# Routing-list buffers and trip structure of the expert loop in the mixture-of-experts phase

A Trainium2 kernel in raw Bass, reviewed for correctness before it was run.

## The reference

~~~python
import math
import jax, jax.numpy as jnp
from jax import lax
import numpy as np
D_MODEL = 1024
BATCH = 1
SEQ = 1024
DEPTH = 1
DEC_BATCH = 1
DEC_SEQ = 64
PAST_LEN = 256
CHUNK = 64
QBLOCK = 128
ROPE_THETA = 500000.0
MLA_HEADS = 8
MLA_NOPE = 64
MLA_ROPE = 32
MLA_V = 64
MLA_Q_RANK = 256
MLA_KV_RANK = 256
MLA_SCALE = (MLA_NOPE + MLA_ROPE) ** -0.5
DIFF_HEADS = 4
DIFF_D = 64
DIFF_V = 2 * DIFF_D
DIFF_ROT = DIFF_D // 4
DIFF_SCALE = DIFF_D ** -0.5
MIX_WIDTH = MLA_HEADS * MLA_V + DIFF_HEADS * DIFF_V
IN_SPLITS = (MLA_Q_RANK,
             MLA_Q_RANK + MLA_KV_RANK,
             MLA_Q_RANK + MLA_KV_RANK + MLA_ROPE,
             MLA_Q_RANK + MLA_KV_RANK + MLA_ROPE + DIFF_HEADS * 2 * DIFF_D,
             MLA_Q_RANK + MLA_KV_RANK + MLA_ROPE + 2 * DIFF_HEADS * 2 * DIFF_D)
IN_COLS = MLA_Q_RANK + MLA_KV_RANK + MLA_ROPE + 2 * DIFF_HEADS * 2 * DIFF_D + DIFF_HEADS * DIFF_V
N_GROUPS = 4
EXP_PER_GROUP = 8
N_EXPERTS = N_GROUPS * EXP_PER_GROUP
TOP_K = 2
D_EXPERT = 256
ALPHA = (2.0 * DEPTH) ** 0.25
BETA = (8.0 * DEPTH) ** -0.25
EPS_LN = 1e-5
EPS_RMS = 1e-6
kernel_name = 'hymba_mla_diffattn_hmoe_deepnorm_step'
def layer_norm(x, g, b):
    xf = x.astype(jnp.float32)
    mu = jnp.mean(xf, -1, keepdims=True)
    var = jnp.mean(jnp.square(xf - mu), -1, keepdims=True)
    return ((xf - mu) * lax.rsqrt(var + EPS_LN) * g + b).astype(x.dtype)
def rms_norm(x, g):
    xf = x.astype(jnp.float32)
    return (xf * lax.rsqrt(jnp.mean(xf * xf, -1, keepdims=True) + EPS_RMS) * g).astype(x.dtype)
def rope(x, pos):
    r = x.shape[-1]
    inv = ROPE_THETA ** (-jnp.arange(0, r, 2, dtype=jnp.float32) / r)
    ang = pos.astype(jnp.float32)[:, None] * inv
    ang = ang.reshape(ang.shape[0], *([1] * (x.ndim - 3)), r // 2)
    cos, sin = jnp.cos(ang), jnp.sin(ang)
    x1 = x[..., : r // 2].astype(jnp.float32)
    x2 = x[..., r // 2:].astype(jnp.float32)
    return jnp.concatenate([x1 * cos - x2 * sin, x1 * sin + x2 * cos], -1).astype(x.dtype)
def partial_rope(x, pos):
    return jnp.concatenate([rope(x[..., :DIFF_ROT], pos), x[..., DIFF_ROT:]], -1)
def token_projections(x, pos, w_in, q_norm, w_uq, kv_norm):
    B, S, _ = x.shape
    z = jnp.einsum('bsd,dc->bsc', x, w_in)
    c_q, c_kv, k_r, dq, dk, dv = jnp.split(z, IN_SPLITS, axis=-1)
    q = jnp.einsum('bsr,rc->bsc', rms_norm(c_q, q_norm), w_uq).reshape(B, S, MLA_HEADS, MLA_NOPE + MLA_ROPE)
    q_nope = q[..., :MLA_NOPE]
    q_pe = rope(q[..., MLA_NOPE:], pos)
    ckv = rms_norm(c_kv, kv_norm)
    kpe = rope(k_r, pos)
    dq = partial_rope(dq.reshape(B, S, DIFF_HEADS, 2, DIFF_D), pos)
    dk = partial_rope(dk.reshape(B, S, DIFF_HEADS, 2, DIFF_D), pos)
    dv = dv.reshape(B, S, DIFF_HEADS, DIFF_V)
    return q_nope, q_pe, ckv, kpe, dq, dk, dv
def mla_expand(ckv, w_ukv):
    B, K, _ = ckv.shape
    kv = jnp.einsum('bkr,rc->bkc', ckv, w_ukv).reshape(B, K, MLA_HEADS, MLA_NOPE + MLA_V)
    return kv[..., :MLA_NOPE], kv[..., MLA_NOPE:]
def mla_core(q_nope, q_pe, k_nope, k_pe, v, mask):
    s = (jnp.einsum('bqhd,bkhd->bhqk', q_nope, k_nope)
         + jnp.einsum('bqhr,bkr->bhqk', q_pe, k_pe)).astype(jnp.float32) * MLA_SCALE
    if mask is not None:
        s = jnp.where(mask, s, -jnp.inf)
    p = jax.nn.softmax(s, axis=-1).astype(v.dtype)
    return jnp.einsum('bhqk,bkhd->bqhd', p, v)
def diff_core(q, k, v, lam, mask):
    s = jnp.einsum('bqhcd,bkhcd->bchqk', q, k).astype(jnp.float32) * DIFF_SCALE
    if mask is not None:
        s = jnp.where(mask, s, -jnp.inf)
    p = jax.nn.softmax(s, axis=-1)
    a = (p[:, 0] - lam * p[:, 1]).astype(v.dtype)
    return jnp.einsum('bhqk,bkhe->bqhe', a, v)
def diff_lambda(lq1, lk1, lq2, lk2, lam_init):
    f32 = jnp.float32
    return (jnp.exp(jnp.sum(lq1.astype(f32) * lk1.astype(f32)))
            - jnp.exp(jnp.sum(lq2.astype(f32) * lk2.astype(f32))) + lam_init)
def prompt_blocks(core, q_args):
    B, S = q_args[0].shape[:2]
    nblk = S // QBLOCK
    key_chunk = jnp.arange(S) // CHUNK
    def split(a):
        return jnp.moveaxis(a.reshape(B, nblk, QBLOCK, *a.shape[2:]), 1, 0)
    def body(args):
        i, qs = args
        q_chunk = (i * QBLOCK + jnp.arange(QBLOCK)) // CHUNK
        mask = key_chunk[None, :] <= q_chunk[:, None]
        return core(*qs, mask)
    out = lax.map(body, (jnp.arange(nblk), tuple(split(a) for a in q_args)))
    return jnp.moveaxis(out, 0, 1).reshape(B, S, *out.shape[3:])
def hier_moe(h, w_rg, b_rg, w_re, b_re, w_g, w_u, w_d):
    shp = h.shape
    t = h.reshape(-1, shp[-1])
    g_logit = (t @ w_rg + b_rg).astype(jnp.float32)
    g_prob = jax.nn.softmax(g_logit, axis=-1)
    g_idx = jnp.argmax(g_logit, axis=-1)
    g_w = jnp.take_along_axis(g_prob, g_idx[:, None], axis=-1)
    e_logit = (t @ w_re + b_re).astype(jnp.float32).reshape(-1, N_GROUPS, EXP_PER_GROUP)
    e_in = jnp.take_along_axis(e_logit, g_idx[:, None, None], axis=1)[:, 0]
    e_prob = jax.nn.softmax(e_in, axis=-1)
    top_p, top_i = lax.top_k(e_prob, TOP_K)
    top_p = top_p / jnp.sum(top_p, -1, keepdims=True)
    expert_id = g_idx[:, None] * EXP_PER_GROUP + top_i
    gate = jnp.einsum('tk,tke->te', g_w * top_p,
                      jax.nn.one_hot(expert_id, N_EXPERTS, dtype=jnp.float32)).astype(h.dtype)
    hid = jax.nn.silu(jnp.einsum('td,edf->tef', t, w_g)) * jnp.einsum('td,edf->tef', t, w_u)
    y = jnp.einsum('tef,efd->td', hid * gate[..., None], w_d)
    return y.reshape(shp)
def block_output(x, mla_o, diff_o, w_out, ln1_g, ln1_b, ln2_g, ln2_b,
                 w_rg, b_rg, w_re, b_re, w_g, w_u, w_d):
    B, S = x.shape[:2]
    merged = jnp.concatenate([mla_o.reshape(B, S, -1), diff_o.reshape(B, S, -1)], -1)
    a = jnp.einsum('bsm,md->bsd', merged, w_out)
    h = layer_norm(ALPHA * x + a, ln1_g, ln1_b)
    return layer_norm(ALPHA * h + hier_moe(h, w_rg, b_rg, w_re, b_re, w_g, w_u, w_d), ln2_g, ln2_b)
def setup_inputs(seed: int = 0) -> dict:
    key = jax.random.key(seed)
    ks = jax.random.split(key, 32)
    f32 = jnp.float32
    def nrm(k, shape, scale=1.0):
        return jax.random.normal(k, shape, f32) * scale
    in_col_scale = jnp.concatenate([jnp.ones((IN_COLS - DIFF_HEADS * DIFF_V,), f32),
                                    jnp.full((DIFF_HEADS * DIFF_V,), BETA, f32)])
    ukv_col_scale = jnp.tile(jnp.concatenate([jnp.ones((MLA_NOPE,), f32), jnp.full((MLA_V,), BETA, f32)]),
                             MLA_HEADS)
    return {
        'x_prompt': nrm(ks[0], (BATCH, SEQ, D_MODEL)),
        'x_sample': nrm(ks[1], (DEC_BATCH, DEC_SEQ, D_MODEL)),
        'cache_mla_ckv': nrm(ks[2], (DEPTH, DEC_BATCH, PAST_LEN, MLA_KV_RANK)),
        'cache_mla_kpe': nrm(ks[3], (DEPTH, DEC_BATCH, PAST_LEN, MLA_ROPE)),
        'cache_diff_k': nrm(ks[4], (DEPTH, DEC_BATCH, PAST_LEN, DIFF_HEADS, 2 * DIFF_D)),
        'cache_diff_v': nrm(ks[5], (DEPTH, DEC_BATCH, PAST_LEN, DIFF_HEADS, DIFF_V), BETA),
        'w_in': nrm(ks[6], (DEPTH, D_MODEL, IN_COLS), D_MODEL ** -0.5) * in_col_scale,
        'mla_q_norm': 1.0 + nrm(ks[7], (DEPTH, MLA_Q_RANK), 0.02),
        'mla_w_uq': nrm(ks[8], (DEPTH, MLA_Q_RANK, MLA_HEADS * (MLA_NOPE + MLA_ROPE)), MLA_Q_RANK ** -0.5),
        'mla_kv_norm': 1.0 + nrm(ks[9], (DEPTH, MLA_KV_RANK), 0.02),
        'mla_w_ukv': nrm(ks[10], (DEPTH, MLA_KV_RANK, MLA_HEADS * (MLA_NOPE + MLA_V)), MLA_KV_RANK ** -0.5) * ukv_col_scale,
        'diff_lambda_q1': nrm(ks[11], (DEPTH, DIFF_D), 0.1),
        'diff_lambda_k1': nrm(ks[12], (DEPTH, DIFF_D), 0.1),
        'diff_lambda_q2': nrm(ks[13], (DEPTH, DIFF_D), 0.1),
        'diff_lambda_k2': nrm(ks[14], (DEPTH, DIFF_D), 0.1),
        'diff_subln': 1.0 + nrm(ks[15], (DEPTH, DIFF_V), 0.02),
        'w_out': nrm(ks[16], (DEPTH, MIX_WIDTH, D_MODEL), MIX_WIDTH ** -0.5 * BETA),
        'ln1_g': 1.0 + nrm(ks[17], (DEPTH, D_MODEL), 0.02),
        'ln1_b': nrm(ks[18], (DEPTH, D_MODEL), 0.02),
        'ln2_g': 1.0 + nrm(ks[19], (DEPTH, D_MODEL), 0.02),
        'ln2_b': nrm(ks[20], (DEPTH, D_MODEL), 0.02),
        'w_route_group': nrm(ks[21], (DEPTH, D_MODEL, N_GROUPS), D_MODEL ** -0.5),
        'b_route_group': nrm(ks[22], (DEPTH, N_GROUPS), 0.01),
        'w_route_expert': nrm(ks[23], (DEPTH, D_MODEL, N_EXPERTS), D_MODEL ** -0.5),
        'b_route_expert': nrm(ks[24], (DEPTH, N_EXPERTS), 0.01),
        'w_exp_gate': nrm(ks[25], (DEPTH, N_EXPERTS, D_MODEL, D_EXPERT), D_MODEL ** -0.5 * BETA),
        'w_exp_up': nrm(ks[26], (DEPTH, N_EXPERTS, D_MODEL, D_EXPERT), D_MODEL ** -0.5 * BETA),
        'w_exp_down': nrm(ks[27], (DEPTH, N_EXPERTS, D_EXPERT, D_MODEL), D_EXPERT ** -0.5 * BETA),
    }
def reference(x_prompt, x_sample, cache_mla_ckv, cache_mla_kpe, cache_diff_k, cache_diff_v,
              w_in, mla_q_norm, mla_w_uq, mla_kv_norm, mla_w_ukv,
              diff_lambda_q1, diff_lambda_k1, diff_lambda_q2, diff_lambda_k2, diff_subln,
              w_out, ln1_g, ln1_b, ln2_g, ln2_b,
              w_route_group, b_route_group, w_route_expert, b_route_expert,
              w_exp_gate, w_exp_up, w_exp_down):
    pos_p = jnp.arange(SEQ)
    pos_s = PAST_LEN + jnp.arange(x_sample.shape[1])
    hp, hs = x_prompt, x_sample
    ckv_p_l, kpe_p_l, dk_p_l, dv_p_l = [], [], [], []
    ckv_s_l, kpe_s_l, dk_s_l, dv_s_l = [], [], [], []
    for l in range(DEPTH):
        lam_init = 0.8 - 0.6 * math.exp(-0.3 * l)
        lam = diff_lambda(diff_lambda_q1[l], diff_lambda_k1[l], diff_lambda_q2[l], diff_lambda_k2[l], lam_init)
        out_args = (w_out[l], ln1_g[l], ln1_b[l], ln2_g[l], ln2_b[l],
                    w_route_group[l], b_route_group[l], w_route_expert[l], b_route_expert[l],
                    w_exp_gate[l], w_exp_up[l], w_exp_down[l])
        qn, qp, ckv, kpe, dq, dk, dv = token_projections(hp, pos_p, w_in[l], mla_q_norm[l], mla_w_uq[l], mla_kv_norm[l])
        kn, vm = mla_expand(ckv, mla_w_ukv[l])
        mla_o = prompt_blocks(lambda a, b_, m: mla_core(a, b_, kn, kpe, vm, m), (qn, qp))
        diff_o = prompt_blocks(lambda a, m: diff_core(a, dk, dv, lam, m), (dq,))
        diff_o = rms_norm(diff_o, diff_subln[l]) * (1.0 - lam_init)
        ckv_p_l.append(ckv)
        kpe_p_l.append(kpe)
        dk_p_l.append(dk.reshape(*dk.shape[:3], 2 * DIFF_D))
        dv_p_l.append(dv)
        hp = block_output(hp, mla_o, diff_o, *out_args)
        qn_s, qp_s, ckv_s, kpe_s, dq_s, dk_s, dv_s = token_projections(hs, pos_s, w_in[l], mla_q_norm[l], mla_w_uq[l], mla_kv_norm[l])
        ckv_all = jnp.concatenate([cache_mla_ckv[l], ckv_s], axis=1)
        kpe_all = jnp.concatenate([cache_mla_kpe[l], kpe_s], axis=1)
        kn_all, vm_all = mla_expand(ckv_all, mla_w_ukv[l])
        mla_o_s = mla_core(qn_s, qp_s, kn_all, kpe_all, vm_all, None)
        past_k = cache_diff_k[l]
        dk_all = jnp.concatenate([past_k.reshape(*past_k.shape[:3], 2, DIFF_D), dk_s], axis=1)
        dv_all = jnp.concatenate([cache_diff_v[l], dv_s], axis=1)
        diff_o_s = rms_norm(diff_core(dq_s, dk_all, dv_all, lam, None), diff_subln[l]) * (1.0 - lam_init)
        ckv_s_l.append(ckv_s)
        kpe_s_l.append(kpe_s)
        dk_s_l.append(dk_s.reshape(*dk_s.shape[:3], 2 * DIFF_D))
        dv_s_l.append(dv_s)
        hs = block_output(hs, mla_o_s, diff_o_s, *out_args)
    return (hp, hs,
            jnp.stack(ckv_p_l), jnp.stack(kpe_p_l), jnp.stack(dk_p_l), jnp.stack(dv_p_l),
            jnp.stack(ckv_s_l), jnp.stack(kpe_s_l), jnp.stack(dk_s_l), jnp.stack(dv_s_l))
_drawn_inputs = setup_inputs
def setup_inputs(seed=0):
    import zlib
    import numpy as np
    out = dict(_drawn_inputs(seed))
    spreads = {}
    factors = {'cache_mla_ckv': 3.377,
     'cache_mla_kpe': 6.285,
     'mla_q_norm': 8.0,
     'mla_w_uq': 2.899,
     'mla_kv_norm': 2.714,
     'diff_lambda_k1': 3.471,
     'diff_lambda_q2': 3.296,
     'diff_lambda_k2': 4.925,
     'diff_subln': 8.0,
     'ln1_g': 2.767,
     'ln1_b': 2.847,
     'ln2_g': 8.051,
     'ln2_b': 8.373,
     'b_route_group': 8.0,
     'b_route_expert': 25.051}
    for name, (base, spread) in spreads.items():
        noise = np.random.default_rng([zlib.crc32(name.encode()), seed]).standard_normal(out[name].shape)
        drawn = base * np.exp(spread * noise) if base else spread * noise
        out[name] = __import__('jax').numpy.asarray(drawn.astype(out[name].dtype))
    for name, factor in factors.items():
        out[name] = (out[name] * factor).astype(out[name].dtype)
    return out
~~~

## The kernel before

This version passed the check below.

Parts that the change does not touch are left out, as marked.

~~~python
from contextlib import ExitStack
import concourse.bass as bass
import numpy as np
from concourse import mybir
F32 = mybir.dt.float32
U32 = mybir.dt.uint32
I32 = mybir.dt.int32
ALU = mybir.AluOpType
ACT = mybir.ActivationFunctionType
AX = mybir.AxisListType
P = 128
D = 1024
KD = D // P
SEQ, DEC, PAST = 1024, 64, 256
NT = SEQ // P
TOK = SEQ + DEC
KEYS = SEQ + PAST + DEC
QR = KVR = 256
ROPE = 32
NOPE = 64
HM, QD, VM = 8, NOPE + ROPE, 64
HD, DD, VD, ROT = 4, 64, 128, 16
IN_COLS = QR + KVR + ROPE + 3 * HD * 2 * DD
ZC = [(0, 512), (512, 32), (544, 512), (1056, 512), (1568, 512)]
MLA_SCALE = float(QD) ** -0.5
DIFF_SCALE = float(DD) ** -0.5
LAM_INIT = 0.8 - 0.6
ALPHA = 2.0 ** 0.25
EPS_LN, EPS_RMS = 1e-5, 1e-6
NG, EPG = 4, 8
NE = NG * EPG
FE = 256
NEG = -3.0e38
SLOTS = 4
SWEEPS = 9
PAD = 65535
C_ID, C_TRI, C_ONE, C_IOTA, C_DESC, C_TOK, C_HALF, C_THR = 0, 128, 256, 384, 416, 424, 433, 442
C_N = 450
ROPE_N = 2 * (ROPE // 2 + ROT // 2)
class Chain:
    def __init__(self, eng, sem):
        self.eng, self.sem, self.base, self.n = eng, sem, 0, 0
    def inc(self, ins):
        ins.then_inc(self.sem, 1)
        self.n += 1
    def wait(self):
        self.eng.wait_ge(self.sem, self.base + self.n)
    def __call__(self, ins):
        self.inc(ins)
# ... lines 50 to 56 left out
ORDER = [7, 6, 4, 8, 1, 0, 2, 3, 5]
BIG = [i for i in ORDER if 4 <= i < NT]
PAIR = 2 * len(ORDER)
MLA_TILES = HM * len(ORDER)
class Tile:
    def __init__(self, diff, j, k):
        if not diff and isinstance(j, int) and j == HM // 2 - 1 and k >= PAIR:
            diff, j, k = True, 0, k - PAIR
        turn, r = divmod(k, PAIR)
        self.exists = not isinstance(j, int) or (0 <= j + turn and not (diff and j + turn >= HD // 2))
        self.diff, self.j = diff, j + turn
        self.i = ORDER[r % 9]
# ... lines 69 to 78 left out
def is_tile(t, last):
    return not isinstance(t, int) or 0 <= t <= last
def rows_of(t):
    return DEC if isinstance(t, int) and t == NT else P
def need(eng, sem, value):
    if not isinstance(value, int) or value > 0:
        eng.wait_ge(sem, value)
def build(nc, a, out):
    with ExitStack() as ctx:
        def dram(name, shape, dt=F32):
            return nc.dram_tensor(name, shape, dt, kind="Internal").ap()
        def sem(name):
            return ctx.enter_context(nc.semaphore(name))
# ... lines 92 to 94 left out
        h_d, pair_d = dram("h_d", [TOK, D]), dram("pair_d", [2 * TOK, D])
        list_d = dram("list_d", [SWEEPS * P, NE, 4], U32)
        top = [(nc.sbuf_base + 63) // 64 * 64]
        def place(at, name, shape, dt=F32):
            size = int(np.prod(shape[1:])) * 4
            t = nc.alloc_sbuf_tensor_at(name, shape, dt, offset=at[0])
            at[0] += (size + 31) // 32 * 32
            assert at[0] <= nc.sbuf_usable_end, (name, at[0])
            return t
        const = place(top, "const", [P, C_N])
        wgu, wdn = [None] * SLOTS, [None] * SLOTS
        for s in range(2):
            wgu[s] = place(top, f"wgu{s}", [P, KD, 2 * FE])
# ... lines 108 to 142 left out
        m3 = list(m2)
        w_o = place(m3, "w_o_sb", [P, KD, D])
        m4 = list(m3)
        hi = [nc.sbuf_usable_end - (KD * 2 * FE + 2 * D) * 4 - 64]
        hi[0] = hi[0] // 64 * 64
        hi_base = hi[0]
        wgu[2] = place(hi, "wgu2", [P, KD, 2 * FE])
        wdn[2] = place(hi, "wdn2", [P, FE // P, D])
        hq = [place(m3, f"hq{p}", [P, TOK]) for p in range(2)]
        hk = [place(m3, f"hk{p}", [P, KEYS]) for p in range(2)]
# ... lines 153 to 160 left out
        xr = [place(m4, f"xr{p}", [P, D]) for p in range(2)]
        mT = [place(m4, f"mT{p}", [P, KD, P]) for p in range(2)]
        r1 = [place(m4, f"r1{p}", [P, D]) for p in range(2)]
        hT = [place(m4, f"hT{p}", [P, KD, P]) for p in range(2)]
        g1b, b1b = place(m4, "g1b", [P, D]), place(m4, "b1b", [P, D])
        subln = place(m4, "subln", [P, VD])
        w_r = place(m4, "w_r_sb", [P, KD, NG + NE])
        b_r = place(m4, "b_r_sb", [P, NG + NE])
        sq = [place(m4, f"sq{p}", [P, HD, VD]) for p in range(2)]
# ... lines 170 to 189 left out
        rowf = place(m4, "rowf", [P, 2])
        row = [place(m4, f"row{p}", [P, 2, 1], U32) for p in range(2)]
        entry = [place(m4, f"entry{p}", [P, 2, 4], U32) for p in range(2)]
        cntm = place(m4, "cntm", [P, 1])
        over = place(m4, "over", [P, 8])
        nover = place(m4, "nover", [P, 1])
        assert m4[0] <= hi_base, (m4[0], hi_base)
        m5 = list(m2)
        wgu[3] = place(m5, "wgu3", [P, KD, 2 * FE])
        wdn[3] = place(m5, "wdn3", [P, FE // P, D])
        m5[0] = max(m5[0], m4[0])
        more = place(m5, "more", [P, 1], I32)
        tab = [place(m5, f"tab{s}", [P, 4], U32) for s in range(SLOTS)]
        m6 = [m2[0] + (KD * 2 * FE + 2 * D) * 4]
        hg = [place(m6, f"hg{p}", [P, D]) for p in range(2)]
        hgT = [place(m6, f"hgT{p}", [P, KD, P]) for p in range(2)]
        sil = [place(m6, f"sil{p}", [P, FE]) for p in range(2)]
        hid = [place(m6, f"hid{p}", [P, FE]) for p in range(2)]
        hidT = [place(m6, f"hidT{p}", [P, 2, P]) for p in range(2)]
        y = [place(m6, f"y{p}", [P, D]) for p in range(2)]
        g2b, b2b = place(m6, "g2b", [P, D]), place(m6, "b2b", [P, D])
        assert m6[0] <= m5[0] or True
        assert m6[0] <= hi_base
        m7 = [nc.sbuf_base // 64 * 64 + 64 + (C_N * 4 + 31) // 32 * 32]
        NF = 3
# ... lines 215 to 221 left out
        ps = ctx.enter_context(nc.psum_tensor("ps", [P, 8, 512], F32))
        ident = const[:, C_ID:C_ID + P]
        names = """const_in lam_in lam_prod lam_exp lam_done x_made rope_in wuq_in
# ... lines 225 to 231 left out
            pre_made rows_done cnt_made swp_done before0
            hg_zero hgT_made hgT_copied gu_made silu_done hid_done hidT_made hidT_copied dn_made
            y_lo y_hi add_done fstat frstd fmul fin_done fnorm ln2_in""".split()
        S = {n: sem(n) for n in names}
        x_in_s = [sem(f"x_in_s{p}") for p in range(2)]
        win_s = [sem(f"win_s{c}") for c in range(len(ZC))]
        cache_s = [sem(f"cache_s{p}") for p in range(2)]
        st_s = [sem(f"st_s{p}") for p in range(2)]
        head_s = [sem(f"head_s{p}") for p in range(2)]
        xr_s = [sem(f"xr_s{p}") for p in range(2)]
        h_st = [sem(f"h_st{p}") for p in range(2)]
        ent_s = [sem(f"ent_s{p}") for p in range(2)]
        w_s = [sem(f"w_s{s}") for s in range(SLOTS)]
        tab_s = [sem(f"tab_s{s}") for s in range(SLOTS)]
        hg_s = [sem(f"hg_s{p}") for p in range(2)]
        y_s = [sem(f"y_s{p}") for p in range(2)]
        f_in = [sem(f"f_in{p}") for p in range(NF)]
        f_out = [sem(f"f_out{p}") for p in range(NF)]
        FULL_ST = 16 * 11
        block = ctx.enter_context(nc.Block())
        def settle(eng):
            eng.sem_inc(S["settled"], 1)
        def key_col(t):
            return SEQ + PAST if isinstance(t, int) and t == NT else t * P
        @block.sync
        def _(sp):
            def load_x(t, p):
                need(sp, S["xT_made"], t - 1)
                if not isinstance(t, int) or t >= 2:
                    sp.wait_ge(S["q_roped"], t - 1)
                R = rows_of(t)
# ... lines 263 to 265 left out
            def store_early(t, p):
                R, last = rows_of(t), isinstance(t, int) and t == NT
                def row(name):
                    dst = out["new_" + name + ("_s" if last else "_p")][0, 0]
# ... lines 270 to 279 left out
            def store_keys(t, p, R, col):
# ... lines 281 to 284 left out
                settle(sp)
                for half in range(2):
                    sp.dma_start(kT_d[half::2, 0:NOPE, bass.ds(col, R)].rearrange("h d k -> d h k"),
                                 knT[p][NOPE * half:NOPE * (half + 1), :, 0:R]).then_inc(st_s[p], 16)
                sp.wait_ge(S["v_copied"], 1 + t)
                sp.dma_start(v_d[bass.ds(col, R), :], vs[p][0:R, :]).then_inc(st_s[p], 16)
# ... lines 291 to 293 left out
            def store_late(t, p):
                R = rows_of(t)
# ... lines 296 to 299 left out
                sp.dma_start(qT_d[:, :, bass.ds(t * P, R)].rearrange("h d k -> d h k"),
                             qT[p][:, :, 0:R]).then_inc(st_s[p], 16)
            def load_expert(s, e):
                sp.dma_start(wgu[s][:, :, 0:FE], a["w_exp_gate"][0, bass.ds(e, 1)].rearrange(
                    "a (k p) f -> p (a k) f", p=P)).then_inc(w_s[s], 16)
                sp.dma_start(wgu[s][:, :, FE:2 * FE], a["w_exp_up"][0, bass.ds(e, 1)].rearrange(
                    "a (k p) f -> p (a k) f", p=P)).then_inc(w_s[s], 16)
                sp.dma_start(wdn[s][:], a["w_exp_down"][0, bass.ds(e, 1)].rearrange(
                    "a (k p) f -> p (a k) f", p=P)).then_inc(w_s[s], 16)
            sp.dma_start(const[:], a["const_table"]).then_inc(S["const_in"], 16)
            load_x(0, 0)
# ... lines 311 to 360 left out
            def load_mla(h, p):
                if not isinstance(h, int):
                    sp.wait_ge(S["o_made"], 2 + 9 * (h - 1))
                sp.dma_start(hq[p][0:QD, :], qT_d[bass.ds(h, 1)].rearrange("a d t -> (a d) t")).then_inc(head_s[p], 16)
# ... lines 365 to 377 left out
            sp.dma_start(w_o[:], a["w_out"][0].rearrange("(k p) c -> p k c", p=P)).then_inc(S["wo_in"], 16)
            load_expert(2, 2)
            with sp.Fori(1, HM // 2) as i:
                load_mla(2 * i, 0)
                load_mla(2 * i + 1, 1)
            with sp.Fori(0, HD // 2) as i:
                load_diff(2 * i, 0)
                load_diff(2 * i + 1, 1)
# ... lines 386 to 393 left out
            def load_xr(t, p):
                need(sp, S["hT_made"], t - 1)
                R = rows_of(t)
                src = a["x_sample"][0] if R == DEC else a["x_prompt"][0, bass.ds(t * P, P), :]
                sp.dma_start(xr[p][0:R, :], src).then_inc(xr_s[p], 16)
            def body3(t, p):
                if is_tile(t + 1, NT):
                    load_xr(t + 1, 1 - p)
                if is_tile(t, NT):
                    R = rows_of(t)
                    sp.wait_ge(S["h_done"], t + 1)
                    sp.dma_start(h_d[bass.ds(t * P, R), :], merged[0:R, bass.ds(t, 1), :].rearrange("p a d -> p (a d)")).then_inc(h_st[p], 16)
            for t in (-1, 0, 1, 2):
                body3(t, t % 2)
            with sp.Fori(0, 2) as i:
                body3(3 + 2 * i, 1)
                body3(4 + 2 * i, 0)
            body3(7, 1)
            body3(8, 0)
            sp.wait_ge(S["op_made"], NT + 1)
            load_expert(3, 3)
            sp.wait_ge(ent_s[0], 32 * 5)
            sp.wait_ge(ent_s[1], 32 * 4)
            def load_list(s, g):
                sweep, e = (0, s) if isinstance(g, int) else (g // (NE // SLOTS), (g % (NE // SLOTS)) * SLOTS + s)
                sp.dma_start(tab[s][:], list_d[bass.ds(sweep * P, P), bass.ds(e, 1), :].rearrange(
                    "p a w -> p (a w)")).then_inc(tab_s[s], 16)
            for s in range(SLOTS):
                load_list(s, 0)
            sp.wait_ge(S["cnt_made"], 1)
            for dst, name in ((g2b, "ln2_g"), (b2b, "ln2_b")):
                sp.wait_ge(S["rows_done"], NT + 1)
                sp.dma_start(dst[:], a[name][0].partition_broadcast(P)).then_inc(S["ln2_in"], 16)
            sp.wait_ge(S["swp_done"], 1)
            n = sp.value_load(more[0:1, 0:1], min_val=0, max_val=SWEEPS - 1) + 1
            with sp.Fori(1, n * (NE // SLOTS)) as g:
                for s in range(SLOTS):
                    e = g * SLOTS + s
                    sp.wait_ge(S["dn_made"], e - SLOTS + 1)
                    load_expert(s, (g % (NE // SLOTS)) * SLOTS + s)
                    sp.wait_ge(y_s[s % 2], (e - SLOTS) // 2 * 16 + 16)
                    load_list(s, g)
            sp.wait_ge(y_s[0], n * (NE // 2) * 16)
            sp.wait_ge(y_s[1], n * (NE // 2) * 16)
            def load_pairs(t, f):
                R = rows_of(t)
                for k, dst in enumerate((y0, y1)):
                    sp.dma_start(dst[f][0:R, :], pair_d[k * TOK + t * P:k * TOK + t * P + R, :]).then_inc(f_in[f], 16)
            for t in range(NF):
                load_pairs(t, t)
            for t in range(NT + 1):
                R = rows_of(t)
                sp.wait_ge(S["fin_done"], t + 1)
                dst = out["y_sample"][0] if t == NT else out["y_prompt"][0, t * P:(t + 1) * P, :]
# ... lines 448 to 454 left out
        def _(pe):
            def turn(bank, col, src, R, n):
                return pe.transpose(ps[0:n, bank, col:col + R], src, const[0:R, C_ID:C_ID + R])
            def xT_of(t, p):
                R = rows_of(t)
                pe.wait_ge(x_in_s[p], (t // 2 + 1) * 32)
                for half in range(2):
                    need(pe, S["kn_copied"] if half == 0 else S["v_copied"], t - 1)
                    for k in range(4):
                        mm = turn(4 + half, k * P, x_in[p][0:R, (4 * half + k) * P:(4 * half + k + 1) * P], R, P)
                mm.then_inc(S["xT_made"], 1)
            def z_of(t, p, c):
                R, (c0, n), bank = rows_of(t), ZC[c], (0, 1, 2, 3, 1)[c]
                if isinstance(t, int) and t == 0:
                    pe.wait_ge(win_s[c], 16)
                if c == 0:
# ... lines 471 to 476 left out
                if c == 4:
                    pe.wait_ge(S["kr_copied"], t + 1)
                for k in range(KD):
                    mm = pe.matmul(ps[0:R, bank, 0:n], xT[p][:, k, 0:R], w_in[:, k, c0:c0 + n],
                                   start=k == 0, stop=k == KD - 1)
                mm.then_inc(S["z_made"], 1)
            def turn_keys(t, p, R, heads):
                pe.wait_ge(S["norm_done"], t + 1) if heads else pe.wait_ge(cache_s[p], 48)
                if isinstance(t, int) and t > NT + 1:
                    pe.wait_ge(S["cT_copied"], t)
                else:
# ... lines 488 to 501 left out
                need(pe, S["kn_copied"], t)
                for half, bank in ((0, 7), (1, 4)) if heads else ((1, 4),):
                    for h in range(HD):
                        mm = turn(bank, h * P, zqk[p][0:R, half, 2 * h:2 * h + 2, :].rearrange("p a d -> p (a d)"), R, P)
# ... lines 506 to 527 left out
            def turn_q(t, p):
                R = rows_of(t)
# ... lines 530 to 580 left out
            def turn_p(a):
# ... lines 582 to 585 left out
                for half in range(2 if a.big else 1):
# ... lines 587 to 592 left out
                    for b in range(4 * half, min(a.blocks, 4 * half + 4)):
                        w = min(P, a.keys - b * P)
                        mm = turn(4 + half, (b % 4) * P, pr[a.p][0][0:a.rows, b * P:b * P + w], a.rows, w)
                    mm.then_inc(S["t_hi" if half else "t_lo"], 1)
            def values(a):
                V = VD if a.diff else VM
# ... lines 599 to 624 left out
            for k in range(-4, 0):
                step2(False, 0, k)
            with pe.Fori(0, HM // 2 - 1) as j:
                for k in range(PAIR):
                    step2(False, j, k)
# ... lines 630 to 634 left out
            def mT_of(t, p):
                R = rows_of(t)
                pe.wait_ge(S["md_done"], t + 1)
                need(pe, S["mT_copied"], t)
                for k in range(KD):
                    mm = turn(4 + k // 4, (k % 4) * P, msrc[p][0:R, k * P:(k + 1) * P], R, P)
                mm.then_inc(S["mT_made"], 1)
            msrc = r1
            def project(t, p):
                R = rows_of(t)
                pe.wait_ge(S["mT_copied"], t + 1)
                need(pe, S["res_done"], t - 1)
                for half in range(2):
                    for k in range(KD):
                        mm = pe.matmul(ps[0:R, 2 * p + half, :], mT[p][:, k, 0:R], w_o[:, k, 512 * half:512 * (half + 1)],
                                       start=k == 0, stop=k == KD - 1)
                mm.then_inc(S["op_made"], 1)
            def hT_of(t, p):
                R = rows_of(t)
                pe.wait_ge(S["h_done"], t + 1)
                need(pe, S["shift_done"], t)
                need(pe, S["rows_done"], t - 1)
                for k in range(KD):
                    mm = turn(6 + k // 4, (k % 4) * P, hrow[p][0:R, k * P:(k + 1) * P], R, P)
                mm.then_inc(S["hT_made"], 1)
            hrow = xr
            def route(t, p):
                R = rows_of(t)
                pe.wait_ge(S["hT_copied"], t + 1)
                for k in range(KD):
                    mm = pe.matmul(ps[0:R, 6, 0:NG + NE], hT[p][:, k, 0:R], w_r[:, k, :], start=k == 0, stop=k == KD - 1)
                mm.then_inc(S["lg_made"], 1)
            def positions(t, p):
                R = rows_of(t)
# ... lines 669 to 682 left out
            pe.wait_ge(S["o_done"], 2 + 9 * (HM + HD))
            pe.wait_ge(S["wo_in"], 16)
            pe.wait_ge(S["ph3_in"], 16 * 7)
            for t in (-1, 0, 1, 2):
                body3(t, t % 2)
            with pe.Fori(0, 2) as i:
                body3(3 + 2 * i, 1)
                body3(4 + 2 * i, 0)
            for t in range(7, NT + 3):
                body3(t, t % 2)
            pe.wait_ge(S["rows_done"], NT + 1)
            pe.matmul(ps[:, 6, 0:NE], const[:, C_ONE:C_ONE + P], before[(NT + 1) % 2][:], start=True, stop=True).then_inc(S["cnt_made"], 1)
            def rows_turned(e, s, loops):
                p = s % 2
                pe.wait_ge(hg_s[p], (e // 2 + 1) * 16)
                need(pe, S["hgT_copied"], 2 * e)
                for k in range(KD):
                    mm = turn(2 + k // 4, (k % 4) * P, hg[p][:, k * P:(k + 1) * P], P, P)
                    if k % 4 == 3:
                        mm.then_inc(S["hgT_made"], 1)
            def gate_up(e, s, lots):
                p = s % 2
                pe.wait_ge(w_s[s], lots * 48)
                pe.wait_ge(S["hgT_copied"], 2 * e + 2)
                need(pe, S["hid_done"], e - 1)
                for k in range(KD):
                    mm = pe.matmul(ps[:, p, :], hgT[p][:, k, :], wgu[s][:, k, :], start=k == 0, stop=k == KD - 1)
                mm.then_inc(S["gu_made"], 1)
            def hidden_turned(e, s):
                p = s % 2
                pe.wait_ge(S["hid_done"], e + 1)
                need(pe, S["hidT_copied"], e)
                for k in range(2):
                    mm = turn(4, k * P, hid[p][:, k * P:(k + 1) * P], P, P)
                mm.then_inc(S["hidT_made"], 1)
            def down(e, s):
                p = s % 2
                pe.wait_ge(S["hidT_copied"], e + 1)
                need(pe, S["y_lo"], e)
                need(pe, S["y_hi"], e)
                for half in range(2):
                    for k in range(2):
                        mm = pe.matmul(ps[:, 5 + half, :], hidT[p][:, k, :], wdn[s][:, k, 512 * half:512 * (half + 1)],
                                       start=k == 0, stop=k == 1)
                mm.then_inc(S["dn_made"], 1)
            def body4(g, first):
                for s in range(SLOTS):
                    e = g * SLOTS + s
                    rows_turned(e, s, g)
                    if not first or s >= 2:
                        down(e - 2, (s - 2) % SLOTS)
                    if not first or s >= 1:
                        hidden_turned(e - 1, (s - 1) % SLOTS)
                    gate_up(e, s, g + 1)
            pe.wait_ge(S["swp_done"], 1)
            n = pe.value_load(more[0:1, 0:1], min_val=0, max_val=SWEEPS - 1) + 1
            body4(0, True)
            with pe.Fori(1, n * (NE // SLOTS)) as g:
                body4(g, False)
            E = n * NE
            down(E - 2, SLOTS - 2)
            hidden_turned(E - 1, SLOTS - 1)
            down(E - 1, SLOTS - 1)
        @block.scalar
        def _(act):
            def copy(dst, src, scale=None):
                return nc.scalar.activation(dst, src, ACT.Copy, scale=1.0 if scale is None else scale)
            def xT_copy(t, p):
                R = rows_of(t)
                act.wait_ge(S["xT_made"], t + 1)
                need(act, S["z_made"], 5 * (t - 1))
                ins = copy(xT[p][:, :, 0:R], ps[:, 4:6, :].rearrange("p b (k r) -> p (b k) r", r=P)[:, :, 0:R])
                ins.then_inc(S["xT_copied"], 1)
            def latents(t, p):
                R = rows_of(t)
# ... lines 758 to 763 left out
            def keep(t, p, c):
                R = rows_of(t)
# ... lines 766 to 783 left out
            def q_copy(t, p):
                R = rows_of(t)
# ... lines 786 to 788 left out
            def v_copy(t, p, R):
                act.wait_ge(S["v_made"], t + 1)
                if isinstance(t, int) and t > NT:
                    act.wait_ge(st_s[p], FULL_ST * (4 if p else 5))
                copy(vs[p][0:R, :], ps[0:R, 5, :]).then_inc(S["v_copied"], 1)
            def qT_copy(t, p):
                R = rows_of(t)
# ... lines 796 to 860 left out
            for k in (-3, -2, -1):
                step2(False, 0, k)
            with act.Fori(0, HM // 2 - 1) as j:
                for k in range(PAIR):
                    step2(False, j, k)
# ... lines 866 to 870 left out
            def body3(t, p):
                if is_tile(t - 2, NT):
                    R = rows_of(t - 2)
# ... lines 874 to 876 left out
                if is_tile(t - 1, NT):
                    R = rows_of(t - 1)
# ... lines 879 to 881 left out
                if is_tile(t + 1, NT):
                    R = rows_of(t + 1)
# ... lines 884 to 887 left out
            for t in (-1, 0, 1, 2):
                body3(t, t % 2)
            with act.Fori(0, 2) as i:
                body3(3 + 2 * i, 1)
                body3(4 + 2 * i, 0)
            for t in range(7, NT + 3):
                body3(t, t % 2)
            def rows_copy(e, s):
                p = s % 2
                act.wait_ge(S["hgT_made"], 2 * e + 1)
                need(act, S["gu_made"], e - 1)
                copy(hgT[p][:, 0:4, :], ps[:, 2, :].rearrange("p (k r) -> p k r", r=P)).then_inc(S["hgT_copied"], 1)
            def silu(e, s):
                p = s % 2
                act.wait_ge(S["gu_made"], e + 1)
                need(act, S["hid_done"], e - 1)
                nc.scalar.activation(sil[p][:], ps[:, p, 0:FE], ACT.Silu).then_inc(S["silu_done"], 1)
            def y_copy(e, s):
                p = s % 2
                act.wait_ge(S["dn_made"], e + 1)
                need(act, y_s[p], (e // 2) * 16)
                copy(y[p][:, 0:512], ps[:, 5, :], tab[s][:, 2:3].bitcast(F32)).then_inc(S["y_lo"], 1)
            def body4(g, first):
                for s in range(SLOTS):
                    e = g * SLOTS + s
                    rows_copy(e, s)
                    if not first or s >= 2:
                        y_copy(e - 2, (s - 2) % SLOTS)
                    silu(e, s)
            act.wait_ge(S["swp_done"], 1)
            n = act.value_load(more[0:1, 0:1], min_val=0, max_val=SWEEPS - 1) + 1
            body4(0, True)
            with act.Fori(1, n * (NE // SLOTS)) as g:
                body4(g, False)
            y_copy(n * NE - 2, SLOTS - 2)
            y_copy(n * NE - 1, SLOTS - 1)
            act.wait_ge(S["ln2_in"], 32)
            for t in range(NT + 1):
                R, f = rows_of(t), t % NF
                act.wait_ge(S["frstd"], 2 * t + 2)
                nc.scalar.activation(y1[f][0:R, :], y0[f][0:R, :], ACT.Identity, bias=fve[f][0:R, :],
                                     scale=frs[f][0:R, :]).then_inc(S["fnorm"], 1)
        @block.vector
        def _(ve_):
            v = nc.vector
            ch = Chain(ve_, S["ch_dve"])
            def rotate(which, x1, x2, cos, sin, shape):
                n = int(np.prod(shape[1:]))
                t = [rt4[which][0:shape[0], k, 0:n] for k in range(4)]
                if len(shape) == 3:
# ... lines 938 to 944 left out
            def norms(t, p):
                R = rows_of(t)
# ... lines 947 to 968 left out
            def kpT_copy(t, p, R):
                ve_.wait_ge(S["kpT_made"], t + 1)
                if isinstance(t, int) and t > NT:
                    ve_.wait_ge(st_s[p], FULL_ST * (4 if p else 5))
                v.tensor_copy(kpT[p][:, 0:R], ps[0:ROPE, 5, 0:R]).then_inc(S["kpT_copied"], 1)
            def dT_copy(t, p, R, first):
                ve_.wait_ge(S["dT_made"], t + 1)
                for half in range(first, 2):
                    ins = v.tensor_copy(dT[p][:, half, :, 0:R],
                                        ps[:, (7, 4)[half], :].rearrange("p (k r) -> p k r", r=P)[:, :, 0:R])
                ins.then_inc(S["dT_copied"], 1)
            def kn_copy(t, p, R):
# ... lines 981 to 1045 left out
            def o_copy(a):
                V = VD if a.diff else VM
# ... lines 1048 to 1082 left out
            def merged_norm(t, p):
                R = rows_of(t)
# ... lines 1085 to 1096 left out
            def layer1(t, p):
                R = rows_of(t)
# ... lines 1099 to 1119 left out
            def choose(t, p):
                R = rows_of(t)
# ... lines 1122 to 1139 left out
            def list_rows(t, p):
                R = rows_of(t)
# ... lines 1142 to 1146 left out
                ch(v.tensor_tensor(gates[p][0:R, 1:2], exped[p][0:R, 4:5], gates[p][0:R, 0:1], ALU.mult))
                if not isinstance(t, int) or t >= 2:
                    ve_.wait_ge(ent_s[p], 32 * (t // 2))
                tok = const[0:R, bass.ds(C_TOK + t, 1)]
# ... lines 1151 to 1178 left out
            for t in (-1, 0, 1, 2):
                body3(t, t % 2)
            with ve_.Fori(0, 2) as i:
                ch.enter(i, 74)
                body3(3 + 2 * i, 1)
# ... lines 1184 to 1192 left out
            def rows_copy(e, s):
# ... lines 1194 to 1196 left out
                ve_.wait_ge(S["hgT_copied"], 2 * e + 1)
                v.tensor_copy(hgT[p][:, 4:8, :], ps[:, 3, :].rearrange("p (k r) -> p k r", r=P)).then_inc(S["hgT_copied"], 1)
            def hidden(e, s):
                p = s % 2
                ve_.wait_ge(S["silu_done"], e + 1)
                need(ve_, S["hidT_made"], e - 1)
                v.tensor_tensor(hid[p][:], sil[p][:], ps[:, p, FE:2 * FE], ALU.mult).then_inc(S["hid_done"], 1)
            def hidT_copy(e, s):
                p = s % 2
                ve_.wait_ge(S["hidT_made"], e + 1)
                need(ve_, S["dn_made"], e - 1)
                v.tensor_copy(hidT[p][:].rearrange("p k r -> p (k r)"), ps[:, 4, 0:2 * P]).then_inc(S["hidT_copied"], 1)
            def y_copy(e, s):
                p = s % 2
                ve_.wait_ge(S["dn_made"], e + 1)
                need(ve_, y_s[p], (e // 2) * 16)
                v.tensor_scalar(y[p][:, 512:1024], ps[:, 6, :], tab[s][:, 2:3].bitcast(F32), None, ALU.mult).then_inc(S["y_hi"], 1)
            def body4(g, first):
                for s in range(SLOTS):
                    e = g * SLOTS + s
                    rows_copy(e, s)
                    if not first or s >= 2:
                        y_copy(e - 2, (s - 2) % SLOTS)
                    if not first or s >= 1:
                        hidT_copy(e - 1, (s - 1) % SLOTS)
                    hidden(e, s)
            ve_.wait_ge(S["swp_done"], 1)
            n = ve_.value_load(more[0:1, 0:1], min_val=0, max_val=SWEEPS - 1) + 1
            for k in range(2):
                ins = v.memset(hg[k][:], 0.0)
            ins.then_inc(S["hg_zero"], 1)
            body4(0, True)
            with ve_.Fori(1, n * (NE // SLOTS)) as g:
                body4(g, False)
            E = n * NE
            y_copy(E - 2, SLOTS - 2)
            hidT_copy(E - 1, SLOTS - 1)
            y_copy(E - 1, SLOTS - 1)
            ve_.wait_ge(S["ln2_in"], 32)
            def fin_stats(t):
                R, f = rows_of(t), t % NF
                ve_.wait_ge(f_in[f], 32 * (t // NF + 1))
                ch(v.scalar_tensor_tensor(out=y0[f][0:R, :], in0=merged[0:R, t, :], scalar=ALPHA, in1=y0[f][0:R, :],
                                          op0=ALU.mult, op1=ALU.add))
                ch(v.tensor_tensor(y0[f][0:R, :], y0[f][0:R, :], y1[f][0:R, :], ALU.add))
                for half in range(2):
                    ch.inc(v.bn_stats(fst[f][0:R, half, :], y0[f][0:R, 512 * half:512 * (half + 1)]))
                ch.wait()
                v.bn_aggr(fmv[f][0:R, :], fst[f][0:R].rearrange("p a b -> p (a b)")).then_inc(S["fstat"], 1)
            def fin_mul(t):
# ... lines 1247 to 1255 left out
        def _(po):
# ... lines 1257 to 1262 left out
            def rms(t, p):
                R = rows_of(t)
# ... lines 1265 to 1268 left out
            for t in range(3):
                rms(t, t % 2)
            with po.Fori(0, 2) as i:
                ch.enter(i, 2)
                rms(3 + 2 * i, 1)
# ... lines 1274 to 1277 left out
            def squares(t, p):
                R = rows_of(t)
# ... lines 1280 to 1285 left out
            def layer1(t, p):
                R = rows_of(t)
# ... lines 1288 to 1293 left out
            def scatter_rows(t, p):
                R = rows_of(t)
                po.wait_ge(S["rows_done"], t + 1)
                if isinstance(t, int) and t == 0:
                    po.wait_ge(S["pads_out"], 16 * SWEEPS)
                settle(po)
# ... lines 1300 to 1312 left out
            for t in (-1, 0, 1, 2):
                body3(t, t % 2)
            with po.Fori(0, 2) as i:
                ch.enter(i, 6)
                body3(3 + 2 * i, 1)
                body3(4 + 2 * i, 0)
            ch.leave(2)
            for t in range(7, NT + 4):
                body3(t, t % 2)
            def gather(e, s, lots):
                p = s % 2
                po.wait_ge(tab_s[s], lots * 16)
                need(po, S["hgT_made"], 2 * (e - 1))
                settle(po)
                g.indirect_dma_start(hg[p][:], None, h_d, bass.IndirectOffsetOnAxis(ap=tab[s][:, 0:1], axis=0),
                                     bounds_check=TOK - 1, oob_is_err=False).then_inc(hg_s[p], 16)
            def scatter(e, s):
                p = s % 2
                po.wait_ge(S["y_lo"], e + 1)
                po.wait_ge(S["y_hi"], e + 1)
                settle(po)
                g.indirect_dma_start(pair_d, bass.IndirectOffsetOnAxis(ap=tab[s][:, 1:2], axis=0), y[p][:], None,
                                     bounds_check=2 * TOK - 1, oob_is_err=False).then_inc(y_s[p], 16)
            po.wait_ge(S["hg_zero"], 1)
            po.wait_ge(h_st[0], 16 * 5)
            po.wait_ge(h_st[1], 16 * 4)
            po.wait_ge(S["swp_done"], 1)
            n = po.value_load(more[0:1, 0:1], min_val=0, max_val=SWEEPS - 1) + 1
            def body4(gr, first):
                for s in range(SLOTS):
                    e = gr * SLOTS + s
                    gather(e, s, gr + 1)
                    if not first or s >= 3:
                        scatter(e - 3, (s - 3) % SLOTS)
            body4(0, True)
            with po.Fori(1, n * (NE // SLOTS)) as gr:
                body4(gr, False)
            for k in (3, 2, 1):
                scatter(n * NE - k, SLOTS - k)
            po.wait_ge(S["ln2_in"], 32)
            for t in range(NT + 2):
                if t <= NT:
                    R, f = rows_of(t), t % NF
                    po.wait_ge(S["fstat"], t + 1)
                    g_ = rsqrt(frs[f][0:R, :], fmv[f][0:R, 1:2], fve[f][0:R, :], R, 1, 1.0, EPS_LN)
                    g_.then_inc(S["frstd"], 1)
                    po.wait_ge(S["frstd"], 2 * t + 1)
                    ch(g.tensor_tensor(fve[f][0:R, :], fmv[f][0:R, 0:1], frs[f][0:R, :], ALU.mult))
                    g.tensor_scalar(fve[f][0:R, :], fve[f][0:R, :], -1.0, None, ALU.mult).then_inc(S["frstd"], 1)
                if t >= 1:
                    R, f = rows_of(t - 1), (t - 1) % NF
# ... lines 1364 to 1384 left out
_OUTS = [("y_prompt", (1, SEQ, D)), ("y_sample", (1, DEC, D)),
# ... lines 1386 to 1389 left out
def kernel(**inputs):
    import numpy as _np
    import concourse.bacc as _bacc
    from concourse import mybir as _mybir
    from concourse.bass_utils import run_bass_kernel_spmd as _run
    nc = _bacc.Bacc("TRN2", target_bir_lowering=False, num_devices=1)
    arrays, args, outs = {}, {}, {}
# ... lines 1397 to 1399 left out
    for name, value in given.items():
        v = _np.ascontiguousarray(value)
        arrays[f"in_{name}"] = v
        args[name] = nc.dram_tensor(f"in_{name}", v.shape, _mybir.dt.from_np(v.dtype), kind="ExternalInput").ap()
    for name, shape in _OUTS:
        outs[name] = nc.dram_tensor(f"out_{name}", shape, F32, kind="ExternalOutput").ap()
# ... lines 1406 to 1409 left out
~~~

## The change

The expert phase keeps four weight slots but now holds eight routing-list tiles, so the list for an expert is fetched eight experts ahead instead of four. One trip of the dynamic loop therefore covers eight experts on every engine, with `GROUPS = NE // TABS` trips per sweep. Weight slots are addressed as `s % SLOTS`. The list reload is moved ahead of the weight reload, and with eight tiles it waits for the scatter of eight experts back, so that the gather of a later expert no longer waits on a recent scatter.

~~~diff
--- before.py
+++ after.py
@@ -31,8 +31,10 @@
 NE = NG * EPG
 FE = 256
 NEG = -3.0e38
 SLOTS = 4
+TABS = 8
+GROUPS = NE // TABS
 SWEEPS = 9
 PAD = 65535
 C_ID, C_TRI, C_ONE, C_IOTA, C_DESC, C_TOK, C_HALF, C_THR = 0, 128, 256, 384, 416, 424, 433, 442
 C_N = 450
@@ -198,9 +200,9 @@
         wgu[3] = place(m5, "wgu3", [P, KD, 2 * FE])
         wdn[3] = place(m5, "wdn3", [P, FE // P, D])
         m5[0] = max(m5[0], m4[0])
         more = place(m5, "more", [P, 1], I32)
-        tab = [place(m5, f"tab{s}", [P, 4], U32) for s in range(SLOTS)]
+        tab = [place(m5, f"tab{s}", [P, 4], U32) for s in range(TABS)]
         m6 = [m2[0] + (KD * 2 * FE + 2 * D) * 4]
         hg = [place(m6, f"hg{p}", [P, D]) for p in range(2)]
         hgT = [place(m6, f"hgT{p}", [P, KD, P]) for p in range(2)]
         sil = [place(m6, f"sil{p}", [P, FE]) for p in range(2)]
@@ -241,9 +243,9 @@
         xr_s = [sem(f"xr_s{p}") for p in range(2)]
         h_st = [sem(f"h_st{p}") for p in range(2)]
         ent_s = [sem(f"ent_s{p}") for p in range(2)]
         w_s = [sem(f"w_s{s}") for s in range(SLOTS)]
-        tab_s = [sem(f"tab_s{s}") for s in range(SLOTS)]
+        tab_s = [sem(f"tab_s{s}") for s in range(TABS)]
         hg_s = [sem(f"hg_s{p}") for p in range(2)]
         y_s = [sem(f"y_s{p}") for p in range(2)]
         f_in = [sem(f"f_in{p}") for p in range(NF)]
         f_out = [sem(f"f_out{p}") for p in range(NF)]
@@ -414,26 +416,29 @@
             load_expert(3, 3)
             sp.wait_ge(ent_s[0], 32 * 5)
             sp.wait_ge(ent_s[1], 32 * 4)
             def load_list(s, g):
-                sweep, e = (0, s) if isinstance(g, int) else (g // (NE // SLOTS), (g % (NE // SLOTS)) * SLOTS + s)
+                sweep, e = (0, s) if isinstance(g, int) else (g // GROUPS, (g % GROUPS) * TABS + s)
                 sp.dma_start(tab[s][:], list_d[bass.ds(sweep * P, P), bass.ds(e, 1), :].rearrange(
                     "p a w -> p (a w)")).then_inc(tab_s[s], 16)
-            for s in range(SLOTS):
+            for s in range(TABS):
                 load_list(s, 0)
             sp.wait_ge(S["cnt_made"], 1)
             for dst, name in ((g2b, "ln2_g"), (b2b, "ln2_b")):
                 sp.wait_ge(S["rows_done"], NT + 1)
                 sp.dma_start(dst[:], a[name][0].partition_broadcast(P)).then_inc(S["ln2_in"], 16)
             sp.wait_ge(S["swp_done"], 1)
             n = sp.value_load(more[0:1, 0:1], min_val=0, max_val=SWEEPS - 1) + 1
-            with sp.Fori(1, n * (NE // SLOTS)) as g:
-                for s in range(SLOTS):
-                    e = g * SLOTS + s
+            for s in range(SLOTS, TABS):
+                sp.wait_ge(S["dn_made"], s - SLOTS + 1)
+                load_expert(s % SLOTS, s)
+            with sp.Fori(1, n * GROUPS) as g:
+                for s in range(TABS):
+                    e = g * TABS + s
+                    sp.wait_ge(y_s[s % 2], (e - TABS) // 2 * 16 + 16)
+                    load_list(s, g)
                     sp.wait_ge(S["dn_made"], e - SLOTS + 1)
-                    load_expert(s, (g % (NE // SLOTS)) * SLOTS + s)
-                    sp.wait_ge(y_s[s % 2], (e - SLOTS) // 2 * 16 + 16)
-                    load_list(s, g)
+                    load_expert(s % SLOTS, (g % GROUPS) * TABS + s)
             sp.wait_ge(y_s[0], n * (NE // 2) * 16)
             sp.wait_ge(y_s[1], n * (NE // 2) * 16)
             def load_pairs(t, f):
                 R = rows_of(t)
@@ -691,23 +696,23 @@
             for t in range(7, NT + 3):
                 body3(t, t % 2)
             pe.wait_ge(S["rows_done"], NT + 1)
             pe.matmul(ps[:, 6, 0:NE], const[:, C_ONE:C_ONE + P], before[(NT + 1) % 2][:], start=True, stop=True).then_inc(S["cnt_made"], 1)
-            def rows_turned(e, s, loops):
+            def rows_turned(e, s):
                 p = s % 2
                 pe.wait_ge(hg_s[p], (e // 2 + 1) * 16)
                 need(pe, S["hgT_copied"], 2 * e)
                 for k in range(KD):
                     mm = turn(2 + k // 4, (k % 4) * P, hg[p][:, k * P:(k + 1) * P], P, P)
                     if k % 4 == 3:
                         mm.then_inc(S["hgT_made"], 1)
-            def gate_up(e, s, lots):
-                p = s % 2
-                pe.wait_ge(w_s[s], lots * 48)
+            def gate_up(e, s, g):
+                p, w = s % 2, s % SLOTS
+                pe.wait_ge(w_s[w], (g * (TABS // SLOTS) + s // SLOTS + 1) * 48)
                 pe.wait_ge(S["hgT_copied"], 2 * e + 2)
                 need(pe, S["hid_done"], e - 1)
                 for k in range(KD):
-                    mm = pe.matmul(ps[:, p, :], hgT[p][:, k, :], wgu[s][:, k, :], start=k == 0, stop=k == KD - 1)
+                    mm = pe.matmul(ps[:, p, :], hgT[p][:, k, :], wgu[w][:, k, :], start=k == 0, stop=k == KD - 1)
                 mm.then_inc(S["gu_made"], 1)
             def hidden_turned(e, s):
                 p = s % 2
                 pe.wait_ge(S["hid_done"], e + 1)
@@ -721,29 +726,29 @@
                 need(pe, S["y_lo"], e)
                 need(pe, S["y_hi"], e)
                 for half in range(2):
                     for k in range(2):
-                        mm = pe.matmul(ps[:, 5 + half, :], hidT[p][:, k, :], wdn[s][:, k, 512 * half:512 * (half + 1)],
+                        mm = pe.matmul(ps[:, 5 + half, :], hidT[p][:, k, :], wdn[s % SLOTS][:, k, 512 * half:512 * (half + 1)],
                                        start=k == 0, stop=k == 1)
                 mm.then_inc(S["dn_made"], 1)
             def body4(g, first):
-                for s in range(SLOTS):
-                    e = g * SLOTS + s
-                    rows_turned(e, s, g)
+                for s in range(TABS):
+                    e = g * TABS + s
+                    rows_turned(e, s)
                     if not first or s >= 2:
-                        down(e - 2, (s - 2) % SLOTS)
+                        down(e - 2, (s - 2) % TABS)
                     if not first or s >= 1:
-                        hidden_turned(e - 1, (s - 1) % SLOTS)
-                    gate_up(e, s, g + 1)
+                        hidden_turned(e - 1, (s - 1) % TABS)
+                    gate_up(e, s, g)
             pe.wait_ge(S["swp_done"], 1)
             n = pe.value_load(more[0:1, 0:1], min_val=0, max_val=SWEEPS - 1) + 1
             body4(0, True)
-            with pe.Fori(1, n * (NE // SLOTS)) as g:
+            with pe.Fori(1, n * GROUPS) as g:
                 body4(g, False)
             E = n * NE
-            down(E - 2, SLOTS - 2)
-            hidden_turned(E - 1, SLOTS - 1)
-            down(E - 1, SLOTS - 1)
+            down(E - 2, TABS - 2)
+            hidden_turned(E - 1, TABS - 1)
+            down(E - 1, TABS - 1)
         @block.scalar
         def _(act):
             def copy(dst, src, scale=None):
                 return nc.scalar.activation(dst, src, ACT.Copy, scale=1.0 if scale is None else scale)
@@ -907,21 +912,21 @@
                 act.wait_ge(S["dn_made"], e + 1)
                 need(act, y_s[p], (e // 2) * 16)
                 copy(y[p][:, 0:512], ps[:, 5, :], tab[s][:, 2:3].bitcast(F32)).then_inc(S["y_lo"], 1)
             def body4(g, first):
-                for s in range(SLOTS):
-                    e = g * SLOTS + s
+                for s in range(TABS):
+                    e = g * TABS + s
                     rows_copy(e, s)
                     if not first or s >= 2:
-                        y_copy(e - 2, (s - 2) % SLOTS)
+                        y_copy(e - 2, (s - 2) % TABS)
                     silu(e, s)
             act.wait_ge(S["swp_done"], 1)
             n = act.value_load(more[0:1, 0:1], min_val=0, max_val=SWEEPS - 1) + 1
             body4(0, True)
-            with act.Fori(1, n * (NE // SLOTS)) as g:
+            with act.Fori(1, n * GROUPS) as g:
                 body4(g, False)
-            y_copy(n * NE - 2, SLOTS - 2)
-            y_copy(n * NE - 1, SLOTS - 1)
+            y_copy(n * NE - 2, TABS - 2)
+            y_copy(n * NE - 1, TABS - 1)
             act.wait_ge(S["ln2_in"], 32)
             for t in range(NT + 1):
                 R, f = rows_of(t), t % NF
                 act.wait_ge(S["frstd"], 2 * t + 2)
@@ -1211,28 +1216,28 @@
                 ve_.wait_ge(S["dn_made"], e + 1)
                 need(ve_, y_s[p], (e // 2) * 16)
                 v.tensor_scalar(y[p][:, 512:1024], ps[:, 6, :], tab[s][:, 2:3].bitcast(F32), None, ALU.mult).then_inc(S["y_hi"], 1)
             def body4(g, first):
-                for s in range(SLOTS):
-                    e = g * SLOTS + s
+                for s in range(TABS):
+                    e = g * TABS + s
                     rows_copy(e, s)
                     if not first or s >= 2:
-                        y_copy(e - 2, (s - 2) % SLOTS)
+                        y_copy(e - 2, (s - 2) % TABS)
                     if not first or s >= 1:
-                        hidT_copy(e - 1, (s - 1) % SLOTS)
+                        hidT_copy(e - 1, (s - 1) % TABS)
                     hidden(e, s)
             ve_.wait_ge(S["swp_done"], 1)
             n = ve_.value_load(more[0:1, 0:1], min_val=0, max_val=SWEEPS - 1) + 1
             for k in range(2):
                 ins = v.memset(hg[k][:], 0.0)
             ins.then_inc(S["hg_zero"], 1)
             body4(0, True)
-            with ve_.Fori(1, n * (NE // SLOTS)) as g:
+            with ve_.Fori(1, n * GROUPS) as g:
                 body4(g, False)
             E = n * NE
-            y_copy(E - 2, SLOTS - 2)
-            hidT_copy(E - 1, SLOTS - 1)
-            y_copy(E - 1, SLOTS - 1)
+            y_copy(E - 2, TABS - 2)
+            hidT_copy(E - 1, TABS - 1)
+            y_copy(E - 1, TABS - 1)
             ve_.wait_ge(S["ln2_in"], 32)
             def fin_stats(t):
                 R, f = rows_of(t), t % NF
                 ve_.wait_ge(f_in[f], 32 * (t // NF + 1))
@@ -1338,18 +1343,18 @@
             po.wait_ge(h_st[1], 16 * 4)
             po.wait_ge(S["swp_done"], 1)
             n = po.value_load(more[0:1, 0:1], min_val=0, max_val=SWEEPS - 1) + 1
             def body4(gr, first):
-                for s in range(SLOTS):
-                    e = gr * SLOTS + s
+                for s in range(TABS):
+                    e = gr * TABS + s
                     gather(e, s, gr + 1)
                     if not first or s >= 3:
-                        scatter(e - 3, (s - 3) % SLOTS)
+                        scatter(e - 3, (s - 3) % TABS)
             body4(0, True)
-            with po.Fori(1, n * (NE // SLOTS)) as gr:
+            with po.Fori(1, n * GROUPS) as gr:
                 body4(gr, False)
             for k in (3, 2, 1):
-                scatter(n * NE - k, SLOTS - k)
+                scatter(n * NE - k, TABS - k)
             po.wait_ge(S["ln2_in"], 32)
             for t in range(NT + 2):
                 if t <= NT:
                     R, f = rows_of(t), t % NF
~~~

## The check

The check is the build for the chip, then a run in the instruction-level simulator with its race detector on. The run must end, and the outputs must be finite and agree with the reference within bounds. The ways it can end:

A. it passes
B. a data race: two accesses to the same memory (SBUF, PSUM or DRAM) that nothing orders, a PSUM bank conflict among them
C. a semaphore race: a wait that different increments can meet, or an increment or clear that is not ordered with a wait and can change what the wait sees
D. deadlock or hang: instructions wait on each other for ever, whether the build finds the cycle, the simulator stops, or the run times out
E. NaN or inf turns up in an output or on the way
F. wrong values: finite, but they differ from the reference by more than the check allows
G. a read of memory that was never written or still holds another tile's data, or an access out of bounds
H. the build refuses the kernel: no space, an operand or instruction that the hardware rules do not allow, or a check of the builder such as low-precision accumulation
I. the chip stops the program with an error

## The review, before the run

**List tiles `tab[0..7]` (most changed).** SP writes them. GpSimd reads columns 0 and 1 as offsets, and ScalarE and VectorE read column 2.
- Reuse is guarded by `sp.wait_ge(y_s[s % 2], (e - TABS) // 2 * 16 + 16)`. For e=8 the value is 16, so scatter 0 has landed. For e=15 it is 64 on `y_s[1]`, so experts 1, 3, 5 and 7 have landed.
- Scatter e-8 follows `y_lo` and `y_hi`, hence both `y_copy` reads. It also follows gather e-8 through `hg_s`, the PE and `dn_made`.
- Only one scatter per parity is in flight, because `y_copy` waits for `(e // 2) * 16` before the next one. The partial increments of two DMAs cannot mix.
- `tab_s[s]` rises by 16 per trip, against `lots * 16` with `lots = gr + 1`.

**Weight slots.** Slot w receives experts w, w+4, w+8 and so on, 48 counts each.
- `(g * (TABS // SLOTS) + s // SLOTS + 1) * 48` gives 48 for expert 0, 96 for expert 4, 144 for expert 8 and 192 for expert 12.
- Experts 4 to 7 are loaded by the new static loop after `dn_made >= s - 3`, so the slot's previous down matmul is complete.
- The loop continues with `e - SLOTS + 1`: 5 for e=8, which means expert 4 is done. No load is skipped or repeated.
- `down` uses `wdn[s % SLOTS]`. Its argument `(s - 2) % TABS` is congruent to e-2 modulo 4.

**Deadlock.** At step e, SP has already supplied every list and weight up to e-1.
- Its wait on scatter e-8 needs GpSimd to reach gather e-5.
- Its wait for down e-4 needs PE step e-2, which needs gather e-2 and the weights of e-3.
- In the prefix, expert 7 waits for `dn_made >= 4`. Down 3 runs in PE step 5, behind gate_up 4, whose weights were loaded at s=4.
- No wait points forward.

**Indices over sweeps.** `g // GROUPS` and `(g % GROUPS) * TABS + s` cover experts 0 to 31. The largest g is 35, giving sweep 8 and list rows up to 1152, exactly `SWEEPS * P`. All five engines use `n * GROUPS`, so there are no mismatched trips.

**Epilogue.** `TABS - 2`, `TABS - 1` and `TABS - k` agree with `n * 32 - k` modulo 8. Parities p are unchanged because 8 is even.

**PSUM banks, `hg`, `hgT`, `hid`, `y`.** The SBUF tiles and the gate/up banks are indexed by parity, the other banks are fixed, and all are waited on by the global e. The change does not touch those waits. The ordering of bank 4, banks 5 and 6, and the gate/up banks is as before.

**Early list loads.** All eight sweep-0 lists are read after both `ent_s` waits, so `list_d` is fully written. The four extra tiles may lie over attention buffers. Those are finished, since SP has waited on `op_made`, which comes after `o_done` on the PE.

**Space.** This is the place that deserves the least trust. Four more tiles add 128 padded bytes after `m4[0]`.
- `assert m4[0] <= hi_base` does not cover `m5`, so a very tight layout would let `tab` run into `wgu[2]`.
- The need is 32 + 8·32 = 288 bytes past `m4`, where 160 were needed before.
- The visible `m4` tiles from `w_o` on take about 80 KB. Constants, two weight slots and the merged rows take about 88 KB. The high region starts near 188 KB if about 208 KiB is usable, so several kilobytes should remain.
- `m6` ends at m2 + 63488, below the end of `m4`, so no expert-phase tile meets `tab`.

**Semaphores.** Four more are allocated. The arrays total 41 and the names come to roughly one hundred, which should fit in 256, though the reserved share is not visible.

**Numerics.** The arithmetic is the same and runs in the same order per expert.

Chances: A 92, B 2, C 1, D 1, E 0.5, F 1, G 0.5, H 2, I 0.

Forecast: A.

## The result

The version passed the check.

## Which parts matter

Each of these was run through the same check:

- the change without its part at lines 245 to 435 (from `tab_s = [sem(f"tab_s{s}") for s in range(SLOTS)]`) of the kernel before: was refused by the build ("IndexError: list index out of range /   line 1257, in build: @block.gpsimd /   line 1349, in _: body4(0, True)")

## Why

The change deepens the list ring from four to eight tiles and leaves the weight ring at four. Every wait touching either ring therefore had to be recounted, and the recount is consistent.

**List tiles.** SP overwrites `tab[s]` for expert e only after `sp.wait_ge(y_s[s % 2], (e - TABS) // 2 * 16 + 16)`. For e = 8 this is 16 on `y_s[0]`, so expert 0's scatter has landed. For e = 15 it is 64 on `y_s[1]`, the fourth odd scatter, expert 7.

GpSimd issues that scatter after `y_lo` and `y_hi`, so both `y_copy` reads of column 2 are over. The gather's read of column 0 is older still, through `hg_s`, the PE and `dn_made`. The DMA's completion ends the read of column 1.

`need(act, y_s[p], (e // 2) * 16)` and its VectorE twin keep one scatter per parity in flight, so a threshold cannot be filled by another scatter's increments. Had `TABS` become `TABS + 2` in SP's wait, that wait would ask for one scatter too few. SP's `dn_made` wait for expert e-1 would still cover expert e-8's scatter: it ends `down(e - 5)`, which waited for `y_copy(e - 6)`, which waited on `y_s` for the scatter of e-8. Not run.

**Weight slots.** With eight experts per trip, each slot is filled twice. `(g * (TABS // SLOTS) + s // SLOTS + 1) * 48` asks 48 for expert 0, 96 for expert 4 and 144 for expert 8. The old form, `(g + 1) * 48`, would ask 48 again for expert 4, which expert 0's load already met. The PE could then read `wgu[0]` before or during the second load. Not run.

The other direction is `sp.wait_ge(S["dn_made"], e - SLOTS + 1)`, which ends the last read of `wdn` before a reload. In trip 1 at s = 0 it asks 5, so expert 4's down matmuls are complete.

**The prefix.** The loop now starts at expert 8, so experts 4 to 7 need the static `for s in range(SLOTS, TABS)`. In PE code order `gate_up(4)` comes in step 4 and `down(4)` in step 6. Without the prefix, the PE would stop at `gate_up(4)` wanting 96 on `w_s[0]`. SP, at its first loop trip, would then wait for `dn_made` 5, which only `down(4)` gives. Neither could move. Not run.

With the prefix, the load for expert 7 asks for `dn_made` 4. That is `down(3)` in PE step 5, behind `gate_up(4)`, whose weights the prefix loads at s = 4.

**Trips and indices.** All five engines loop to `n * GROUPS`, and `e = g * TABS + s` is the same number everywhere. The epilogue indices `TABS - 1`, `TABS - 2` and `TABS - k` equal `n * 32 - k` modulo 8.

**The run with a part left out.** Without the part covering `tab_s` and SP's list and weight code, the build stops with `IndexError` from `body4(0, True)` in the GpSimd block. GpSimd indexes `tab_s[s]` with s up to 7, and the list keeps four entries. This shows that `tab_s`, indexed by the bare `s`, must grow with the trip. The build stopped before any wait could be tested, so it says nothing about the `y_s` or `w_s` counts.

**Not settled.** The value of `n` in the run is not shown, so the formulas for later sweeps may rest on arithmetic alone. The spare room above `m4` is not visible, and no assert in the printed code bounds `m5` by `hi_base`. The pass speaks against an overlap of `tab` with `wgu[2]` without measuring the gap.

## On a chip

The pass does not show whether fetching lists eight experts ahead saves any time on a chip. The Trainium skill's page "DMA: Bandwidth & Descriptors" says that only the full semaphore count means the data has landed, and that in-flight DMAs sharing a semaphore can fill each other's count. By the code, the list, weight and scatter waits ask for full counts with one use of a slot in flight, but no chip run is shown.

## The review in hindsight

The forecast was right. The deciding step was counting each ring separately: "48 for expert 0, 96 for expert 4, 144 for expert 8 and 192 for expert 12", followed by the remark that experts 4 to 7 come from the new static loop. That covered two of the places where eight lists over four weight slots could have gone wrong.

The deadlock paragraph placed the prefix wait in PE step order, "Down 3 runs in PE step 5, behind gate_up 4", which closes the cycle question for the prefix with real numbers.

On space, the review correctly saw that `assert m4[0] <= hi_base` does not cover `m5`. It could only estimate the remaining room, said so, and kept a small chance for H. The pass agrees with the estimate but does not confirm the figure.

## What to carry to other kernels

When one ring is made deeper and another keeps its depth, recount every threshold per ring: fills per trip, the prologue that covers the first trip, and the distance in each reuse wait. Check that every array indexed by the position in the trip grows with the trip, as `tab_s` does, or is indexed modulo its own length with its thresholds recounted, as `w_s` is; here the run without the part that grows `tab_s` failed at build with an index error. For DMA semaphores, ask for the full count and give each in-flight slot its own semaphore, as the Trainium skill's page "DMA: Bandwidth & Descriptors" advises.
